# Finer-grained weight loading in the mixer and convolution stages, and a re-pipelined hidden-layer path with a new down-projection layout in the expert stage

A Trainium2 kernel in raw Bass, reviewed for correctness before it was run.

## The reference

~~~python
import jax, jax.numpy as jnp
from jax import lax
import numpy as np
D_MODEL = 1024
BATCH = 1
SEQ = 2048
DEPTH = 1
HEAD_DIM = D_MODEL // 16
CONV_HEADS = 8
FFT_GROUPS = 8
CONV_CH = CONV_HEADS * HEAD_DIM
FFT_CH = FFT_GROUPS * HEAD_DIM
MIX_WIDTH = CONV_CH + FFT_CH
MIX_HEADS = CONV_HEADS + FFT_GROUPS
IN_COLS = 3 * CONV_CH + FFT_CH
CONV_K = 3
MEM_LEN = 256
XA_HEADS = 4
XA_HEAD_DIM = D_MODEL // XA_HEADS
N_GROUPS = 4
EXPERTS_PER_GROUP = 8
N_EXPERTS = N_GROUPS * EXPERTS_PER_GROUP
TOP_K = 2
D_EXPERT = D_MODEL // 2
ROUTE_BLOCK = 128
EPS = 1e-6
kernel_name = "hybrid_conv_fourier_xattn_hmoe_encoder"
def rmsnorm(x, g):
    xf = x.astype(jnp.float32)
    y = xf * lax.rsqrt(jnp.mean(xf * xf, axis=-1, keepdims=True) + EPS)
    return (y * g.astype(jnp.float32)).astype(x.dtype)
def parallel_mixer(h, w_in, conv_w, conv_b, head_norm_g, w_out):
    B, S, _ = h.shape
    u = h @ w_in
    b_gate, c_gate, v, u_f = jnp.split(u, [CONV_CH, 2 * CONV_CH, 3 * CONV_CH], axis=-1)
    z = lax.conv_general_dilated(
        c_gate * v, conv_w[:, None, :], window_strides=(1,),
        padding=[(CONV_K // 2, CONV_K // 2)],
        dimension_numbers=("NWC", "WIO", "NWC"),
        feature_group_count=CONV_CH) + conv_b
    y_conv = (b_gate * z).reshape(B, S, CONV_HEADS, HEAD_DIM)
    uf = u_f.reshape(B, S, FFT_GROUPS, HEAD_DIM).astype(jnp.float32)
    y_fft = jnp.fft.fftn(uf, axes=(1, 3), norm="ortho").real.astype(h.dtype)
    heads = jnp.concatenate([y_conv, y_fft], axis=2)
    heads = rmsnorm(heads, head_norm_g)
    return heads.reshape(B, S, MIX_WIDTH) @ w_out
def memory_cross_attention(h, m, w_q, w_kv, w_o):
    B, S, _ = h.shape
    q = (h @ w_q).reshape(B, S, XA_HEADS, XA_HEAD_DIM)
    k, v = jnp.split(m @ w_kv, 2, axis=-1)
    k = k.reshape(B, -1, XA_HEADS, XA_HEAD_DIM)
    v = v.reshape(B, -1, XA_HEADS, XA_HEAD_DIM)
    s = jnp.einsum("bqhd,bkhd->bhqk", q, k).astype(jnp.float32) * (XA_HEAD_DIM ** -0.5)
    p = jax.nn.softmax(s, axis=-1).astype(v.dtype)
    o = jnp.einsum("bhqk,bkhd->bqhd", p, v).reshape(B, S, D_MODEL)
    return o @ w_o
def hierarchical_moe(h, w_rg, b_rg, w_re, b_re, w_gate, w_up, w_down):
    B, S, D = h.shape
    T = B * S
    hf = h.reshape(T, D)
    g_prob = jax.nn.softmax((hf @ w_rg).astype(jnp.float32) + b_rg.astype(jnp.float32), axis=-1)
    g_idx = jnp.argmax(g_prob, axis=-1).astype(jnp.int32)
    g_w = jnp.take_along_axis(g_prob, g_idx[:, None], axis=-1)
    e_logits = ((hf @ w_re).astype(jnp.float32) + b_re.astype(jnp.float32)).reshape(T, N_GROUPS, EXPERTS_PER_GROUP)
    e_logits = jnp.take_along_axis(e_logits, g_idx[:, None, None], axis=1)[:, 0]
    e_prob = jax.nn.softmax(e_logits, axis=-1)
    top_p, top_e = lax.top_k(e_prob, TOP_K)
    gate = (g_w * top_p / jnp.sum(top_p, axis=-1, keepdims=True)).reshape(-1)
    eid = (g_idx[:, None] * EXPERTS_PER_GROUP + top_e.astype(jnp.int32)).reshape(-1)
    tok = jnp.arange(T * TOP_K, dtype=jnp.int32) // TOP_K
    order = jnp.argsort(eid)
    se = eid[order]
    counts = jnp.bincount(eid, length=N_EXPERTS)
    starts = jnp.cumsum(counts) - counts
    padded = (counts + ROUTE_BLOCK - 1) // ROUTE_BLOCK * ROUTE_BLOCK
    pend = jnp.cumsum(padded)
    pstart = pend - padded
    dest = pstart[se] + jnp.arange(T * TOP_K, dtype=jnp.int32) - starts[se]
    n_blk = -(-(T * TOP_K + N_EXPERTS * ROUTE_BLOCK) // ROUTE_BLOCK)
    P = n_blk * ROUTE_BLOCK
    slot_tok = jnp.zeros((P,), jnp.int32).at[dest].set(tok[order])
    slot_w = jnp.zeros((P,), jnp.float32).at[dest].set(gate[order])
    blk_start = jnp.arange(n_blk, dtype=pend.dtype) * ROUTE_BLOCK
    blk_e = jnp.minimum(jnp.searchsorted(pend, blk_start, side="right"), N_EXPERTS - 1)
    xs = hf[slot_tok].reshape(n_blk, ROUTE_BLOCK, D)
    def expert_block(args):
        xb, e = args
        a = xb @ w_gate[e]
        b = xb @ w_up[e]
        return (jax.nn.silu(a) * b) @ w_down[e]
    ys = lax.map(expert_block, (xs, blk_e)).reshape(P, D)
    out = jnp.zeros((T, D), h.dtype).at[slot_tok].add(ys * slot_w[:, None].astype(ys.dtype))
    return out.reshape(B, S, D)
def setup_inputs(seed: int = 0) -> dict:
    key = jax.random.key(seed)
    ks = jax.random.split(key, 24)
    L, D = DEPTH, D_MODEL
    nrm = jax.random.normal
    f32 = jnp.float32
    def gain(k, shape):
        return jnp.ones(shape, f32) + 0.01 * nrm(k, shape, f32)
    return {
        "x": nrm(ks[0], (BATCH, SEQ, D), f32),
        "mem": nrm(ks[1], (BATCH, MEM_LEN, D), f32),
        "norm_mix_g": gain(ks[2], (L, D)),
        "w_in": nrm(ks[3], (L, D, IN_COLS), f32) * D ** -0.5,
        "conv_w": nrm(ks[4], (L, CONV_K, CONV_CH), f32) * CONV_K ** -0.5,
        "conv_b": 0.01 * nrm(ks[5], (L, CONV_CH), f32),
        "head_norm_g": gain(ks[6], (L, MIX_HEADS, HEAD_DIM)),
        "w_out": nrm(ks[7], (L, MIX_WIDTH, D), f32) * MIX_WIDTH ** -0.5,
        "norm_xa_g": gain(ks[8], (L, D)),
        "norm_mem_g": gain(ks[9], (L, D)),
        "w_q": nrm(ks[10], (L, D, D), f32) * D ** -0.5,
        "w_kv": nrm(ks[11], (L, D, 2 * D), f32) * D ** -0.5,
        "w_o": nrm(ks[12], (L, D, D), f32) * D ** -0.5,
        "norm_ffn_g": gain(ks[13], (L, D)),
        "w_route_group": nrm(ks[14], (L, D, N_GROUPS), f32) * D ** -0.5,
        "b_route_group": 0.01 * nrm(ks[15], (L, N_GROUPS), f32),
        "w_route_expert": nrm(ks[16], (L, D, N_EXPERTS), f32) * D ** -0.5,
        "b_route_expert": 0.01 * nrm(ks[17], (L, N_EXPERTS), f32),
        "w_gate": nrm(ks[18], (L, N_EXPERTS, D, D_EXPERT), f32) * D ** -0.5,
        "w_up": nrm(ks[19], (L, N_EXPERTS, D, D_EXPERT), f32) * D ** -0.5,
        "w_down": nrm(ks[20], (L, N_EXPERTS, D_EXPERT, D), f32) * D_EXPERT ** -0.5,
        "final_norm_g": gain(ks[21], (D,)),
    }
def reference(x, mem, norm_mix_g, w_in, conv_w, conv_b, head_norm_g, w_out,
              norm_xa_g, norm_mem_g, w_q, w_kv, w_o,
              norm_ffn_g, w_route_group, b_route_group, w_route_expert, b_route_expert,
              w_gate, w_up, w_down, final_norm_g):
    for l in range(DEPTH):
        x = x + parallel_mixer(rmsnorm(x, norm_mix_g[l]), w_in[l], conv_w[l], conv_b[l],
                               head_norm_g[l], w_out[l])
        x = x + memory_cross_attention(rmsnorm(x, norm_xa_g[l]), rmsnorm(mem, norm_mem_g[l]),
                                       w_q[l], w_kv[l], w_o[l])
        x = x + hierarchical_moe(rmsnorm(x, norm_ffn_g[l]), w_route_group[l], b_route_group[l],
                                 w_route_expert[l], b_route_expert[l],
                                 w_gate[l], w_up[l], w_down[l])
    return rmsnorm(x, final_norm_g)
_drawn_inputs = setup_inputs
def setup_inputs(seed=0):
    import zlib
    import numpy as np
    out = dict(_drawn_inputs(seed))
    spreads = {}
    factors = {'norm_mix_g': 3.113,
     'conv_b': 4.075,
     'head_norm_g': 3.75,
     'norm_xa_g': 8.0,
     'norm_mem_g': 8.0,
     'norm_ffn_g': 3.655,
     'b_route_group': 26.094,
     'b_route_expert': 5.471,
     'final_norm_g': 30.19}
    for name, (base, spread) in spreads.items():
        noise = np.random.default_rng([zlib.crc32(name.encode()), seed]).standard_normal(out[name].shape)
        drawn = base * np.exp(spread * noise) if base else spread * noise
        out[name] = __import__('jax').numpy.asarray(drawn.astype(out[name].dtype))
    for name, factor in factors.items():
        out[name] = (out[name] * factor).astype(out[name].dtype)
    return out
~~~

## The kernel before

This version passed the check below.

Parts that the change does not touch are left out, as marked.

~~~python
from contextlib import ExitStack
import numpy as np
import concourse.bass as bass
from concourse import mybir
F32 = mybir.dt.float32
F32R = mybir.dt.float32r
BF16 = mybir.dt.bfloat16
I32 = mybir.dt.int32
U32 = mybir.dt.uint32
ALU = mybir.AluOpType
ACT = mybir.ActivationFunctionType
AX_X = mybir.AxisListType.X
P = 128
D = 1024
S = 2048
KT = D // P
NT = S // P
HD = 64
CONV = 512
CT = CONV // P
FFT = 512
FG = FFT // HD
NA = HD // 2 + 1
NB = HD // 2 - 1
WA, WB = FG * NA, FG * NB
R16 = S // P
MEM = 256
XH = 4
XD = D // XH
NG, EG = 4, 8
NE = NG * EG
DE = D // 2
EPS = 1e-6
NBLK = 64
NCOL = NBLK + S // P
BIG = 1e30
BANK = 512
# ... lines 38 to 60 left out
def fourier_front(nc, io, scratch):
    ctx = ExitStack()
    with ctx:
        sb = lambda name, shape, dt=F32: ctx.enter_context(nc.sbuf_tensor("ff_" + name, shape, dt))
        ps = lambda name, shape, dt=F32: ctx.enter_context(nc.psum_tensor("ff_" + name, shape, dt))
        sem = lambda name: nc.alloc_semaphore(name="ff_" + name)
# ... lines 67 to 146 left out
        def _(act):
# ... lines 148 to 159 left out
            def front(t, u):
# ... lines 161 to 166 left out
                for h in range(2):
# ... lines 168 to 170 left out
                    act.activation(xT_hi[:, u, 4 * h:4 * h + 4].rearrange("p k n -> p (k n)"), pT[:, h],
                                   ACT.Copy).then_inc(s_xh, 1)
            def back(t, u):
                act.wait_ge(s_u, t + 1)
                act.wait_ge(s_rs, t + 1)
                if not is_first(t, 2):
                    act.wait_ge(s_z, 2 * t - 2)
                act.activation(u_hi[:, u], pU[:, u], ACT.Identity, scale=rstd[:, u:u + 1]).then_inc(s_uh, 1)
            def ending(t, u):
                for c in range(2):
                    act.wait_ge(s_z, 2 * t + c + 1)
                    if not is_first(t, 2) and c == 0:
                        act.wait_ge(s_o[u], landed(t, u) - 16)
                    act.activation(z[:, u, c, 0], pZ[:, c], ACT.Copy).then_inc(s_zh, 1)
                act.wait_ge(s_zh, 2 * t + 2)
                act.wait_ge(s_zl, 2 * t + 2)
# ... lines 187 to 200 left out
        def _(dve):
            dve.memset(eps[:], EPS).then_inc(s_eps, 1)
            dve.wait_ge(s_c, 32)
            for c in range(FFT // P):
                dve.wait_ge(s_wsh, c + 1)
                dve.tensor_tensor(wt_lo[:, c], wraw[:, c], wt_hi[:, c], ALU.subtract).then_inc(s_wsl, 1)
            for m in range(KT):
                dve.wait_ge(s_wfh, m + 1)
# ... lines 209 to 216 left out
            def front(t, u):
# ... lines 218 to 222 left out
                for h in range(2):
                    dve.wait_ge(s_xh, 2 * t + h + 1)
                    dve.tensor_tensor(xT_lo[:, u, 4 * h:4 * h + 4].rearrange("p k n -> p (k n)"), pT[:, h],
                                      xT_hi[:, u, 4 * h:4 * h + 4].rearrange("p k n -> p (k n)"),
                                      ALU.subtract).then_inc(s_xl, 1)
            def back(t, u):
                dve.wait_ge(s_uh, t + 1)
                dve.wait_ge(s_rs, t + 1)
                dve.scalar_tensor_tensor(u_lo[:, u], pU[:, u], rstd[:, u:u + 1], u_hi[:, u],
                                         ALU.mult, ALU.subtract).then_inc(s_ul, 1)
            def ending(t, u):
                for c in range(2):
                    dve.wait_ge(s_zh, 2 * t + c + 1)
                    dve.tensor_tensor(z[:, u, c, 1], pZ[:, c], z[:, u, c, 0], ALU.subtract).then_inc(s_zl, 1)
            front(0, 0)
            def step(i, u):
# ... lines 239 to 246 left out
        def _(pe):
# ... lines 248 to 258 left out
            def transposes(t, u):
                pe.wait_ge(s_x[u], landed(t, u))
                for h in range(2):
# ... lines 262 to 266 left out
                    last.then_inc(s_T, 1)
            def project(t, u, half):
                if half == 0:
                    pe.wait_ge(s_xl, 2 * t + 2)
# ... lines 271 to 298 left out
def fourier_back(nc, io, scratch, yT, w_hi, w_lo):
    ctx = ExitStack()
    with ctx:
        sb = lambda name, shape, dt=F32: ctx.enter_context(nc.sbuf_tensor("fb_" + name, shape, dt))
        ps = lambda name, shape, dt=F32: ctx.enter_context(nc.psum_tensor("fb_" + name, shape, dt))
        sem = lambda name: nc.alloc_semaphore(name="fb_" + name)
# ... lines 305 to 338 left out
        def _(sp):
            sp.dma_start(ident[:], io["ident"]).then_inc(s_c, 16)
            sp.dma_start(gain[:], io["head_norm_g"]).then_inc(s_c, 16)
            def tile(t, u):
                if not is_first(t, 2):
                    sp.wait_ge(s_Y, t - 1)
                sp.dma_start(words(z[:, u].rearrange("p c h f -> p (c h f)")),
                             zt[bass.ds(t, 1)].rearrange("o q n -> (o q) n")).then_inc(s_zi[u], 16)
            tiles2(sp, NT, tile)
        @block.gpsimd
        def _(pool):
            pool.dma_start(dft[:], io["dft16"].rearrange("c h p k -> p c h k")).then_inc(s_d, 16)
            pool.dma_start(wraw[:], io["w_out"].rearrange("(k p) d -> p k d", p=P)).then_inc(s_w, 16)
        @block.scalar
        def _(act):
            act.wait_ge(s_c, 32)
            act.wait_ge(s_eps, 1)
            def tile(t, u):
                act.wait_ge(s_Y, t + 1)
                if not is_first(t, 2):
                    act.wait_ge(s_yn, t - 1)
                act.activation(yb[:, u], pY[:, u, WA:], ACT.Copy)
                act.activation(y[:, u, :, 0:NA:NA - 1],
                               pY[:, u, 0:WA].rearrange("p (g c) -> p g c", c=NA)[:, :, 0:NA:NA - 1],
                               ACT.Copy).then_inc(s_yb, 1)
            def deviation(t, u):
                act.wait_ge(s_ss, t + 1)
                act.activation(ms[:, u], ss[:, u], ACT.Sqrt, scale=1.0 / HD, bias=eps[:]).then_inc(s_sd, 1)
            def turned(t, u):
                act.wait_ge(s_T, t + 1)
                act.activation(yT[:, 0].rearrange("p j (k b a) -> p j k b a", b=NT, a=8)[:, :, :, bass.ds(t, 1), :]
                               .rearrange("p j k o a -> p j k (o a)"),
                               pT[:, u].rearrange("p (j a k) -> p j k a", j=CT, a=8), ACT.Copy).then_inc(s_th, 1)
            def weights(k):
                one = lambda x: x[:, bass.ds(k, 1)].rearrange("p o d -> p (o d)")
                act.activation(one(w_hi), one(wraw), ACT.Identity, scale=gain[:, bass.ds(k, 1)]).then_inc(s_wh, 1)
            tile(0, 0)
            deviation(0, 0)
            tile(1, 1)
            turned(0, 0)
            deviation(1, 1)
            act.wait_ge(s_w, 16)
            with act.Fori(1, NT // 2) as i:
                tile(2 * i, 0)
                turned(2 * i - 1, 1)
                deviation(2 * i, 0)
                weights(i - 1)
                tile(2 * i + 1, 1)
                turned(2 * i, 0)
                deviation(2 * i + 1, 1)
            turned(NT - 1, 1)
            weights(NT // 2 - 1)
        @block.vector
        def _(dve):
# ... lines 393 to 410 left out
            def turned(t, u):
# ... lines 412 to 414 left out
                dve.tensor_tensor(view(1), pT[:, u].rearrange("p (j a k) -> p j k a", j=CT, a=8), view(0),
                                  ALU.subtract).then_inc(s_tl, 1)
            def weights(k):
                dve.wait_ge(s_wh, k + 1)
# ... lines 419 to 437 left out
        def _(pe):
            pe.wait_ge(s_c, 32)
            pe.wait_ge(s_d, 16)
            def tile(t, u):
# ... lines 442 to 445 left out
                for (lo, hi, terms) in ((0, WA, ((0, 0), (2, 1))), (WA, FFT, ((0, 1), (1, 0)))):
                    for n, (m, c) in enumerate(terms):
                        last = mm3(pe, pY[:, u, lo:hi], dft[:, m, 0], dft[:, m, 1], zc(c, 0, lo, hi), zc(c, 1, lo, hi),
                                   n == 0, n == 1)
                last.then_inc(s_Y, 1)
            def turned(t, u):
                pe.wait_ge(s_yn, t + 1)
# ... lines 453 to 467 left out
def conv_half(nc, io, scratch):
    CH = BANK
    NCH = S // CH
    QT = CH // P
    ctx = ExitStack()
    with ctx:
        sb = lambda name, shape, dt=F32: ctx.enter_context(nc.sbuf_tensor("cv_" + name, shape, dt))
        ps = lambda name, shape, dt=F32: ctx.enter_context(nc.psum_tensor("cv_" + name, shape, dt))
        sem = lambda name: nc.alloc_semaphore(name="cv_" + name)
# ... lines 477 to 482 left out
        with nc.sbuf_tensor("cv_wraw", [P, 2, 3 * CONV], F32) as wraw:
# ... lines 484 to 522 left out
        H = [(hT_hi, hT_lo), (hN_hi, hN_lo)]
        @block.sync
        def _(sp):
            sp.dma_start(ident[:], io["ident"]).then_inc(s_c, 16)
            sp.dma_start(ones[:], io["head_mean"]).then_inc(s_c, 16)
            sp.dma_start(gain[:], io["norm_mix_g"]).then_inc(s_c, 16)
# ... lines 529 to 532 left out
            for k in range(KT):
                if k >= 2:
                    sp.wait_ge(s_wl, k - 1)
                sp.dma_start(wraw[:, k % 2], io["w_conv"][k * P:(k + 1) * P, :]).then_inc(s_w[k % 2], 16)
                if k in (1, 2):
                    sp.wait_ge(s_T, 2 * k)
                    sp.dma_start(xs[:, k - 1], xt[k + 1]).then_inc(s_x[k - 1], 16)
            with sp.Fori(2, NT // 2) as i:
                for u in range(2):
                    sp.wait_ge(s_T, 4 * i + 2 * u - 2)
                    sp.dma_start(xs[:, u], xt[bass.ds(2 * i + u, 1)].rearrange("o p d -> (o p) d")).then_inc(s_x[u], 16)
        @block.gpsimd
        def _(pool):
# ... lines 546 to 553 left out
        def _(act):
# ... lines 555 to 564 left out
            def turned(t):
                n, q = t // QT, t % QT
                for h in range(2):
# ... lines 568 to 570 left out
                    act.activation(H[n % 2][0][:, 4 * h:4 * h + 4, q * P:(q + 1) * P],
                                   pT[:, h].rearrange("p (k n) -> p k n", k=4), ACT.Copy).then_inc(s_Th, 1)
            def weights(k):
                act.wait_ge(s_w[k % 2], 16 * (k // 2) + 16)
                act.activation(w_hi[:, k], wraw[:, k % 2], ACT.Identity, scale=gain[:, k:k + 1]).then_inc(s_wh, 1)
            def norm(idx):
                act.wait_ge(s_M, idx + 1)
# ... lines 578 to 581 left out
                if idx >= 1:
                    act.wait_ge(s_o, 16 * idx)
                act.activation(yo[:, 0], yc[:, idx % 2], ACT.Copy).then_inc(s_yh, 1)
            statistics(0, 0)
            for k in range(KT):
# ... lines 587 to 591 left out
            for n in range(NCH):
                for j in range(CT):
                    idx = 4 * n + j
                    act.wait_ge(s_C, idx + 1)
                    if idx >= 1:
                        act.wait_ge(s_p, idx)
                    act.activation(cs[:], pC[:], ACT.Copy).then_inc(s_cs, 1)
                    if n + 1 < NCH:
                        statistics(4 * (n + 1) + j, j % 2)
                        turned(4 * (n + 1) + j)
                    act.wait_ge(s_B, idx + 1)
                    if n >= 1:
                        act.wait_ge(s_car, idx - 3)
                    act.activation(bb[:, j, 1:CH + 1], pB[:], ACT.Copy).then_inc(s_bb, 1)
                    if idx >= 1:
                        norm(idx - 1)
# ... lines 608 to 612 left out
            act.wait_ge(s_o, 16 * 4 * NCH)
            act.activation(yo[:, 0, 0:CT], yc[:, 0, 0:CT], ACT.Copy).then_inc(s_yh, 1)
            act.wait_ge(s_yh, 4 * NCH + 1)
            act.wait_ge(s_yl, 4 * NCH + 1)
# ... lines 617 to 621 left out
        def _(dve):
# ... lines 623 to 632 left out
            def turned(t):
                n, q = t // QT, t % QT
                for h in range(2):
                    dve.wait_ge(s_Th, 2 * t + h + 1)
                    dve.tensor_tensor(H[n % 2][1][:, 4 * h:4 * h + 4, q * P:(q + 1) * P],
                                      pT[:, h].rearrange("p (k n) -> p k n", k=4),
                                      H[n % 2][0][:, 4 * h:4 * h + 4, q * P:(q + 1) * P],
                                      ALU.subtract).then_inc(s_Tl, 1)
            def weights(k):
                dve.wait_ge(s_wh, k + 1)
                dve.scalar_tensor_tensor(w_lo[:, k], wraw[:, k % 2], gain[:, k:k + 1], w_hi[:, k],
                                         ALU.mult, ALU.subtract).then_inc(s_wl, 1)
            def convolve(n, j):
                idx = 4 * n + j
# ... lines 647 to 665 left out
            def norm(idx):
# ... lines 667 to 669 left out
                ins = dve.tensor_tensor(yc[:, idx % 2], yc[:, idx % 2], sd[:], ALU.mult)
                ins.then_inc(s_yn, 1)
                dve.wait_ge(s_yn, idx + 1)
                dve.wait_ge(s_yh, idx + 1)
                dve.tensor_tensor(yo[:, 1], yc[:, idx % 2], yo[:, 0], ALU.subtract).then_inc(s_yl, 1)
                dve.sem_inc(s_rd, 1)
            statistics(0, 0)
# ... lines 677 to 706 left out
            dve.wait_ge(s_yh, 4 * NCH + 1)
            dve.tensor_tensor(yo[:, 1, w], yc[:, 0, w], yo[:, 0, w], ALU.subtract).then_inc(s_yl, 1)
        @block.tensor
        def _(pe):
# ... lines 711 to 718 left out
                                            xs[:, t % 2, (4 * h + k) * P:(4 * h + k + 1) * P], ident[:])
                    last.then_inc(s_T, 1)
            def mean(idx, width=CH):
                pe.wait_ge(s_sq, idx + 1)
                if idx >= 1:
                    pe.wait_ge(s_sd, idx)
                pe.matmul(pM[:, 0:width], lhsT=ones[:], rhs=sq[:, 0:width], start=True, stop=True).then_inc(s_M, 1)
            for t in range(QT):
                turned(t)
            pe.wait_ge(s_wl, KT)
            for n in range(NCH):
                hh, hl = H[n % 2]
                pe.wait_ge(s_Tl, 8 * (n + 1))
                for j in range(CT):
                    idx = 4 * n + j
                    for g, bank, done in ((1, pC, s_C), (2, pV, s_V), (0, pB, s_B)):
                        if idx >= 1:
                            pe.wait_ge(*{0: (s_bb, idx), 1: (s_cs, idx), 2: (s_p, idx)}[g])
                        c0 = g * CONV + j * P
                        for k in range(KT):
                            last = mm3(pe, bank[:], w_hi[:, k, c0:c0 + P], w_lo[:, k, c0:c0 + P], hh[:, k], hl[:, k],
                                       k == 0, k == KT - 1)
                        last.then_inc(done, 1)
                        if g == 1 and idx >= 1:
                            mean(idx - 1)
                        if g == 2 and n + 1 < NCH:
                            turned(4 * (n + 1) + j)
            mean(4 * NCH - 1)
            mean(4 * NCH, CT)
def mixer_out(nc, io, scratch, yT, w_hi, w_lo):
    ctx = ExitStack()
    with ctx:
        sb = lambda name, shape, dt=F32: ctx.enter_context(nc.sbuf_tensor("mo_" + name, shape, dt))
        ps = lambda name, shape, dt=F32: ctx.enter_context(nc.psum_tensor("mo_" + name, shape, dt))
        sem = lambda name: nc.alloc_semaphore(name="mo_" + name)
# ... lines 754 to 768 left out
        def _(sp):
            def tile(t, u):
                if not is_first(t, 2):
                    sp.wait_ge(s_O, t - 1)
                sp.dma_start(words(yt[:, u].rearrange("p k h t -> p (k h) t")),
                             yTv[:, :, bass.ds(t * P + 1, P)]).then_inc(s_y[u], 16)
            tiles2(sp, NT, tile)
        @block.scalar
        def _(act):
            def take(t, u):
                act.activation(ft[:, u], yT[:, :, :, bass.ds(t * P, P)], ACT.Copy).then_inc(s_f, 1)
            def store(t, u):
                act.wait_ge(s_a, t + 1)
                act.dma_start(x1t[bass.ds(t, 1)].rearrange("o p d -> (o p) d"), x1[:, u]).then_inc(s_o[u], 16)
            take(0, 0)
            take(1, 1)
# ... lines 785 to 794 left out
        def _(pool):
            def tile(t, u):
                if not is_first(t, 2):
                    pool.wait_ge(s_a, t - 1)
                pool.dma_start(xs[:, u], xt[bass.ds(t, 1)].rearrange("o p d -> (o p) d")).then_inc(s_x[u], 16)
            tiles2(pool, NT, tile)
        @block.vector
# ... lines 802 to 823 left out
def attention_tables(nc, io, G, VW):
    ctx = ExitStack()
    with ctx:
        sb = lambda name, shape, dt=F32: ctx.enter_context(nc.sbuf_tensor("at_" + name, shape, dt))
        ps = lambda name, shape, dt=F32: ctx.enter_context(nc.psum_tensor("at_" + name, shape, dt))
        sem = lambda name: nc.alloc_semaphore(name="at_" + name)
# ... lines 830 to 855 left out
        LOTS = [("w_kv", i) for i in range(2 * KT)] + [(w, i) for w in ("w_q", "w_o") for i in range(2 * XH)]
        NL = len(LOTS)
        block = ctx.enter_context(nc.Block())
        @block.sync
        def _(sp):
            sp.dma_start(ident[:], io["ident"]).then_inc(s_c, 16)
            sp.dma_start(gain_m[:], io["norm_mem_g"]).then_inc(s_c, 16)
            sp.dma_start(gain_q[:], io["norm_xa_g"]).then_inc(s_c, 16)
            for t in range(2):
                sp.dma_start(xs[:, t], mt[t]).then_inc(s_x[t], 16)
            for n, (w, i) in enumerate(LOTS):
                if n < 2:
                    sp.wait_ge(s_T, 2 * n + 2)
                else:
                    sp.wait_ge(s_wl, n - 1)
                sp.dma_start(wraw[:, n % 2], io[w][i]).then_inc(s_w[n % 2], 16)
        @block.scalar
        def _(act):
# ... lines 874 to 888 left out
            def split(n):
                act.wait_ge(s_w[n % 2], 16 * (n // 2 + 1))
                act.activation(w_hi[:, n % 2], wraw[:, n % 2], ACT.Copy).then_inc(s_wh, 1)
            split(0)
            for n, (w, i) in enumerate(LOTS):
                if n + 1 < NL:
                    split(n + 1)
                for m in range({"w_kv": 1, "w_q": 4, "w_o": 2}[w]):
                    c = counts[w]
                    counts[w] += 1
                    if w == "w_kv":
                        act.wait_ge(s_A, c + 1)
                        act.activation(kv_hi[:, c], pA[:, c % 2, 0:MEM], ACT.Copy).then_inc(s_Ah, 1)
                    elif w == "w_q":
                        act.wait_ge(s_G, c + 1)
# ... lines 904 to 906 left out
                    else:
                        act.wait_ge(s_W, c + 1)
                        k, n2 = 2 * (i // 2) + m, i % 2
                        act.activation(VW[0][:, k, n2 * BANK:(n2 + 1) * BANK], pW[:, c % 2], ACT.Copy).then_inc(s_Wh, 1)
        @block.vector
        def _(dve):
# ... lines 913 to 998 left out
def attention(nc, io, scratch, G, VW, logits):
    ctx = ExitStack()
    with ctx:
        sb = lambda name, shape, dt=F32: ctx.enter_context(nc.sbuf_tensor("xa_" + name, shape, dt))
        ps = lambda name, shape, dt=F32: ctx.enter_context(nc.psum_tensor("xa_" + name, shape, dt))
        sem = lambda name: nc.alloc_semaphore(name="xa_" + name)
        NR = NG + NE
# ... lines 1006 to 1085 left out
        def _(act):
            act.wait_ge(s_c, 64)
            act.wait_ge(s_eps, 1)
            act.activation(r_hi[:], rraw[:], ACT.Copy).then_inc(s_rs0, 1)
            def high(k, t, dst, used):
                for h in range(2):
# ... lines 1092 to 1094 left out
                    act.activation(dst[:, 4 * h:4 * h + 4].rearrange("p k n -> p (k n)"), pT[:, h],
                                   ACT.Copy).then_inc(s_h[k], 1)
            def statistics(t, u, src, ss, sd, s_sq, s_sd, s_rs):
                act.activation(junk[:], src[:, u], ACT.Square, accum_out=ss[:, u:u + 1]).then_inc(s_sq, 1)
# ... lines 1099 to 1129 left out
        def _(dve):
            dve.memset(eps[:], EPS).then_inc(s_eps, 1)
            dve.wait_ge(s_c, 64)
            dve.wait_ge(s_rs0, 1)
            dve.tensor_tensor(r_lo[:], rraw[:], r_hi[:], ALU.subtract).then_inc(s_rs0, 1)
            def low(k, t, hi, lo):
                for h in range(2):
                    dve.wait_ge(s_h[k], 2 * t + h + 1)
                    cut = lambda x: x[:, 4 * h:4 * h + 4].rearrange("p k n -> p (k n)")
                    dve.tensor_tensor(cut(lo), pT[:, h], cut(hi), ALU.subtract).then_inc(s_l[k], 1)
            def step(i, u, on):
                if on(i - 2):
# ... lines 1142 to 1186 left out
        def _(pe):
            pe.wait_ge(s_c, 64)
            pe.wait_ge(s_rs0, 2)
            def turn(k, t, src, before):
                for h in range(2):
# ... lines 1192 to 1196 left out
                    last.then_inc(s_T[k], 1)
            def product(out, hi, lo, W, n):
                for k in range(KT):
                    last = mm3(pe, out[:, n], hi[:, k], lo[:, k], W[0][:, k, n * BANK:(n + 1) * BANK],
                               W[1][:, k, n * BANK:(n + 1) * BANK], k == 0, k == KT - 1)
                return last
            def step(i, u, on):
# ... lines 1204 to 1207 left out
                if on(i):
# ... lines 1209 to 1211 left out
                    product(pS, t_hi, t_lo, G, 0)
                    product(pS, t_hi, t_lo, G, 1).then_inc(s_S, 1)
                if on(i - 2):
                    pe.wait_ge(s_h3, i - 1)
# ... lines 1216 to 1225 left out
                if on(i - 1):
                    product(pV, p_hi, p_lo, VW, 1).then_inc(s_V, 1)
                if on(i - 2):
                    pe.wait_ge(s_l["h"], 2 * i - 2)
                    if not is_first(i - 2, 1):
                        pe.wait_ge(s_L, i - 2)
                    for k in range(KT):
                        last = mm3(pe, pR[:, 0:NR], h_hi[:, k], h_lo[:, k], r_hi[:, k], r_lo[:, k], k == 0, k == KT - 1)
                    last.then_inc(s_R, 1)
            schedule(pe, step)
NCK = 6
CW = 4 * DE
def weight_chunk(io, e, c):
    w = io[("w_gate", "w_gate", "w_up", "w_up", "w_down", "w_down")[c]]
    return w[bass.ds(e, 1)].rearrange("o (p c) n -> (o p) (c n)", p=P)[:, c % 2 * CW:(c % 2 + 1) * CW]
def routing(nc, io, logits, slot_tok, slot_w, slot_of, first_block, last_block, n_blocks, all_blocks, raw, w_hi):
    ctx = ExitStack()
    with ctx:
        sb = lambda name, shape, dt=F32: ctx.enter_context(nc.sbuf_tensor("ro_" + name, shape, dt))
        ps = lambda name, shape, dt=F32: ctx.enter_context(nc.psum_tensor("ro_" + name, shape, dt))
        sem = lambda name: nc.alloc_semaphore(name="ro_" + name)
        NP = 2 * NT
        count = sb("count", [P, P])
        tri = sb("tri", [P, P])
# ... lines 1250 to 1274 left out
        s_c, s_st, s_d, s_ex = sem("const"), sem("steps"), sem("differences"), sem("exp")
        s_M, s_R, s_oh, s_S = sem("M"), sem("ranks"), sem("onehots"), sem("slots")
        s_w = [sem("w%d" % c) for c in range(NCK)]
        block = ctx.enter_context(nc.Block())
        @block.sync
        def _(sp):
            for dst, src in ((count, "count"), (tri, "tri"), (ones, "ones"), (before, "before"), (token, "token")):
                sp.dma_start(dst[:], io[src]).then_inc(s_c, 16)
            for c in range(NCK):
                sp.dma_start(raw[:, c], weight_chunk(io, 0, c)).then_inc(s_w[c], 16)
        @block.scalar
        def _(act):
            act.wait_ge(s_d, 1)
            act.activation(ex4[:], d4[:], ACT.Exp).then_inc(s_ex, 1)
            act.wait_ge(s_d, 2)
            act.activation(e2[:], m2[:], ACT.Exp).then_inc(s_ex, 1)
            for c in range(NCK):
                act.wait_ge(s_w[c], 16)
                act.activation(w_hi[:, c], raw[:, c], ACT.Copy)
        @block.tensor
# ... lines 1295 to 1307 left out
        def _(dve):
# ... lines 1309 to 1318 left out
            st.done(dve.tensor_reduce(gm[:], lg, AX_X, ALU.max))
            dve.tensor_tensor(d4[:], lg, wide(gm[:], NG), ALU.subtract).then_inc(s_d, 1)
            st.done(dve.tensor_tensor(tg[:], lg, wide(gm[:], NG), ALU.is_equal))
            first_of(tg[:], NG, gi[:])
# ... lines 1323 to 1336 left out
            first_of(oh[:, 1], NE, ei[:])
            dve.tensor_tensor(m2[:], m2[:], m1[:], ALU.subtract).then_inc(s_d, 1)
            st.done(dve.tensor_tensor(M[:], oh[:, 0], oh[:, 1], ALU.add))
            st.done(dve.memset(Mb[:, 0], 0.0))
# ... lines 1341 to 1385 left out
def experts(nc, io, scratch, slot_tok, slot_w, first_block, last_block, n_blocks, all_blocks, raw, w_hi):
    ctx = ExitStack()
    with ctx:
        sb = lambda name, shape, dt=F32: ctx.enter_context(nc.sbuf_tensor("ex_" + name, shape, dt))
        ps = lambda name, shape, dt=F32: ctx.enter_context(nc.psum_tensor("ex_" + name, shape, dt))
        sem = lambda name: nc.alloc_semaphore(name="ex_" + name)
        HT = DE // P
# ... lines 1393 to 1396 left out
        xT_hi = sb("xT_hi", [P, KT, P], F32R)
        xT_lo = sb("xT_lo", [P, KT, P], F32R)
        sil = sb("sil", [P, DE])
        hm = sb("hm", [P, DE])
        hT_hi = sb("hT_hi", [P, HT, P], F32R)
        hT_lo = sb("hT_lo", [P, HT, P], F32R)
        y = sb("y", [P, D])
        zero = sb("zero", [P, D])
        warm = sb("warm", [P, 1])
        pG, pU = ps("pG", [P, BANK]), ps("pU", [P, BANK])
        pT = ps("pT", [P, 2, BANK])
        pHa, pHb = ps("pHa", [P, BANK]), ps("pHb", [P, BANK])
        pD = ps("pD", [P, 2, BANK])
        s_c, s_warm, s_zero, s_fill = sem("const"), sem("warm"), sem("zero"), sem("filled")
        s_w = [sem("w%d" % c) for c in range(NCK)]
        s_hi, s_lo = sem("w_hi"), sem("w_lo")
        s_row, s_asked, s_x = sem("row"), sem("asked"), sem("rows")
        s_T, s_xh, s_xl = sem("T"), sem("xT_hi"), sem("xT_lo")
        s_G, s_U, s_sil, s_hm = sem("gate"), sem("up"), sem("silu"), sem("hidden")
        s_TH, s_hh, s_hl = sem("TH"), sem("hT_hi"), sem("hT_lo")
        s_D, s_y, s_yo, s_stored = sem("down"), sem("y"), sem("y_out"), sem("all_stored")
# ... lines 1418 to 1429 left out
            with eng.Fori(0, NE - 1) as e:
                expert(e, True)
            expert(NE - 1, False)
        @block.sync
        def _(sp):
            sp.dma_start(ident[:], io["ident"]).then_inc(s_c, 16)
            def load(e):
                for c in range(NCK):
                    sp.wait_ge(s_lo, NCK * e - NCK + c + 1)
                    sp.dma_start(raw[:, c], weight_chunk(io, e, c)).then_inc(s_w[c], 16)
            with sp.Fori(1, NE // 2) as e:
                load(e)
            sp.wait_ge(s_zero, 1)
            used = sp.value_load(all_blocks[0:1, 0:1], min_val=NE, max_val=NBLK - 1)
            with sp.Fori(used, NBLK) as b:
                sp.dma_start(ysr[bass.ds(b, 1)].rearrange("o p d -> (o p) d"), zero[:]).then_inc(s_fill, 16)
            with sp.Fori(NE // 2, NE) as e:
                load(e)
            unused = sp.value_load(all_blocks[0:1, 1:2], min_val=1, max_val=NBLK - NE)
# ... lines 1449 to 1451 left out
        def _(pool):
            def gather(b):
                pool.tensor_copy(row[:], slot_tok[:, bass.ds(b, 1)]).then_inc(s_row, 1)
                pool.wait_ge(s_row, b + 1)
                pool.sem_inc(s_asked, 1)
# ... lines 1457 to 1466 left out
        def _(act):
            def high(e, c):
                act.wait_ge(s_w[c], 16 * e)
                act.activation(w_hi[:, c], raw[:, c], ACT.Copy).then_inc(s_hi, 1)
            def turned(b, h):
                act.wait_ge(s_T, 2 * b + h + 1)
                act.activation(xT_hi[:, 4 * h:4 * h + 4].rearrange("p k n -> p (k n)"), pT[:, h], ACT.Copy).then_inc(s_xh, 1)
            act.sem_inc(s_sil, 1)
            act.sem_inc(s_y, 1)
            act.dma_start(y[:, 0:P], io["ident"]).then_inc(s_yo, 16)
            act.wait_ge(s_c, 16)
            act.activation(warm[:], ident[:, 0:1], ACT.Silu).then_inc(s_warm, 1)
            for h in range(2):
                turned(0, h)
            def body(b, e, last, more):
                act.wait_ge(s_G, b + 1)
                act.wait_ge(s_hm, b + 1)
                act.activation(sil[:], pG[:], ACT.Silu).then_inc(s_sil, 1)
                if last and more:
                    high(e + 1, 0)
                    high(e + 1, 1)
                act.wait_ge(s_U, b + 1)
                turned(b + 1, 0)
                act.wait_ge(s_D, b + 1)
                for h in range(2):
                    act.wait_ge(s_TH, 2 * b + h + 1)
                    act.activation(flat(hT_hi, h), (pHa, pHb)[h][:, 0:2 * P], ACT.Copy).then_inc(s_hh, 1)
                turned(b + 1, 1)
                if last and more:
                    high(e + 1, 2)
                    high(e + 1, 3)
                act.wait_ge(s_D, b + 2)
                act.wait_ge(s_yo, 16 * b + 16)
                act.activation(y[:], pD[:].rearrange("p a b -> p (a b)"), ACT.Identity,
                               scale=slot_w[:, bass.ds(b, 1)]).then_inc(s_y, 1)
                act.wait_ge(s_y, b + 2)
                act.dma_start(ysr[bass.ds(b, 1)].rearrange("o p d -> (o p) d"), y[:]).then_inc(s_yo, 16)
                if last and more:
                    high(e + 1, 4)
# ... lines 1506 to 1511 left out
        def _(dve):
            def low(e, c):
                if not is_first(e, 1):
                    dve.wait_ge(s_hi, NCK * e - NCK + c + 1)
                dve.tensor_tensor(w_lo[:, c], raw[:, c], w_hi[:, c], ALU.subtract).then_inc(s_lo, 1)
            def turned(b, h):
                dve.wait_ge(s_xh, 2 * b + h + 1)
                cut = lambda x: x[:, 4 * h:4 * h + 4].rearrange("p k n -> p (k n)")
                dve.tensor_tensor(cut(xT_lo), pT[:, h], cut(xT_hi), ALU.subtract).then_inc(s_xl, 1)
            dve.sem_inc(s_hm, 1)
            dve.sem_inc(s_hl, 2)
            for c in range(NCK):
                low(0, c)
            for h in range(2):
                turned(0, h)
            def body(b, e, last, more):
                if last and more:
                    low(e + 1, 0)
                dve.wait_ge(s_sil, b + 2)
                dve.wait_ge(s_U, b + 1)
                dve.tensor_tensor(hm[:], sil[:], pU[:], ALU.mult).then_inc(s_hm, 1)
                turned(b + 1, 0)
                for h in range(2):
                    dve.wait_ge(s_hh, 2 * b + h + 1)
                    dve.tensor_tensor(flat(hT_lo, h), (pHa, pHb)[h][:, 0:2 * P], flat(hT_hi, h), ALU.subtract).then_inc(s_hl, 1)
                turned(b + 1, 1)
                if last and more:
                    for c in range(1, NCK):
                        low(e + 1, c)
            each_block(dve, body)
        @block.tensor
        def _(pe):
            pe.sem_inc(s_D, 1)
            pe.wait_ge(s_c, 16)
            def turn(b, h):
                pe.wait_ge(s_x, 16 * b + 16)
                rows = xg[:].rearrange("p (q c) -> p q c", c=KT)
                for k in range(4):
                    ins = pe.transpose(pT[:, h, k * P:(k + 1) * P], rows[:, :, 4 * h + k], ident[:])
                ins.then_inc(s_T, 1)
            for h in range(2):
                turn(0, h)
            def body(b, e, last, more):
                wh = w_hi[:].rearrange("p k (c n) -> p (k c) n", n=DE)
                wl = w_lo[:].rearrange("p k (c n) -> p (k c) n", n=DE)
                pe.wait_ge(s_xl, 2 * b + 2)
                pe.wait_ge(s_lo, NCK * e + 2)
                pe.wait_ge(s_sil, b + 1)
                for k in range(KT):
                    ins = mm3(pe, pG[:], xT_hi[:, k], xT_lo[:, k], wh[:, k], wl[:, k], k == 0, k == KT - 1)
                ins.then_inc(s_G, 1)
                pe.wait_ge(s_lo, NCK * e + 4)
                pe.wait_ge(s_hm, b + 1)
                for k in range(KT):
                    ins = mm3(pe, pU[:], xT_hi[:, k], xT_lo[:, k], wh[:, KT + k], wl[:, KT + k], k == 0, k == KT - 1)
                ins.then_inc(s_U, 1)
                turn(b + 1, 0)
                pe.wait_ge(s_hm, b + 2)
                hc = hm[:].rearrange("p (q c) -> p q c", c=HT)
                for h in range(2):
                    pe.wait_ge(s_hl, 2 * b + h + 1)
                    for k in range(2):
                        ins = pe.transpose((pHa, pHb)[h][:, k * P:(k + 1) * P], hc[:, :, 2 * h + k], ident[:])
                    ins.then_inc(s_TH, 1)
                turn(b + 1, 1)
                pe.wait_ge(s_lo, NCK * e + 6)
                pe.wait_ge(s_y, b + 1)
                wh = w_hi[:, 4:6].rearrange("p k (c n) -> p (k c) n", n=D)
                wl = w_lo[:, 4:6].rearrange("p k (c n) -> p (k c) n", n=D)
                for n in range(2):
                    cut = slice(n * BANK, (n + 1) * BANK)
                    for k in range(HT):
                        if n == 0 and k % 2 == 0:
                            pe.wait_ge(s_hl, 2 * b + k // 2 + 3)
                        ins = mm3(pe, pD[:, n], hT_hi[:, k], hT_lo[:, k], wh[:, k, cut], wl[:, k, cut], k == 0, k == HT - 1)
                ins.then_inc(s_D, 1)
            each_block(pe, body)
def combine(nc, io, scratch, slot_of, out):
    ctx = ExitStack()
    with ctx:
        sb = lambda name, shape, dt=F32: ctx.enter_context(nc.sbuf_tensor("co_" + name, shape, dt))
        sem = lambda name: nc.alloc_semaphore(name="co_" + name)
# ... lines 1594 to 1757 left out
def build(nc, io, out):
    dram = lambda name, *shape: nc.dram_tensor(name, shape, F32).ap()
# ... lines 1760 to 1766 left out
    sb = lambda ctx, name, shape, dt=F32: ctx.enter_context(nc.sbuf_tensor(name, shape, dt))
# ... lines 1768 to 1772 left out
    with ExitStack() as kept:
# ... lines 1774 to 1781 left out
        with ExitStack() as ctx:
            G = [sb(ctx, "G_" + h, [P, KT, XH * MEM], F32R) for h in ("hi", "lo")]
            VW = [sb(ctx, "VW_" + h, [P, KT, D], F32R) for h in ("hi", "lo")]
# ... lines 1785 to 1792 left out
def kernel(**inputs):
# ... lines 1794 to 1797 left out
    io = {k: nc.dram_tensor("in_" + k, v.shape, mybir.dt.from_np(v.dtype), kind="ExternalInput").ap()
          for k, v in arrays.items()}
    out = nc.dram_tensor("out", (S, D), F32, kind="ExternalOutput").ap()
# ... lines 1801 to 1804 left out
~~~

## The change

The change lets work start earlier. `w_out` is fetched in eight row blocks paced by the Fourier tiles, and the convolution's first product waits for each weight slice as it needs it rather than for all of them. In the expert stage the up-projection is split into two 256-column halves in separate PSUM banks, so the hidden product and its transposes overlap the second half. `w_down` is loaded in `(k p)` row order so that the hidden transposes read contiguous columns.

~~~diff
--- before.py
+++ after.py
@@ -347,9 +347,13 @@
             tiles2(sp, NT, tile)
         @block.gpsimd
         def _(pool):
             pool.dma_start(dft[:], io["dft16"].rearrange("c h p k -> p c h k")).then_inc(s_d, 16)
-            pool.dma_start(wraw[:], io["w_out"].rearrange("(k p) d -> p k d", p=P)).then_inc(s_w, 16)
+            for k in range(KT):
+                pool.wait_ge(s_Y, 2 * k + 1)
+                if k:
+                    pool.wait_ge(s_w, 16 * k)
+                pool.dma_start(wraw[:, k], io["w_out"][k * P:(k + 1) * P, :]).then_inc(s_w, 16)
         @block.scalar
         def _(act):
             act.wait_ge(s_c, 32)
             act.wait_ge(s_eps, 1)
@@ -369,16 +373,16 @@
                 act.activation(yT[:, 0].rearrange("p j (k b a) -> p j k b a", b=NT, a=8)[:, :, :, bass.ds(t, 1), :]
                                .rearrange("p j k o a -> p j k (o a)"),
                                pT[:, u].rearrange("p (j a k) -> p j k a", j=CT, a=8), ACT.Copy).then_inc(s_th, 1)
             def weights(k):
+                act.wait_ge(s_w, 16 * k + 16)
                 one = lambda x: x[:, bass.ds(k, 1)].rearrange("p o d -> p (o d)")
                 act.activation(one(w_hi), one(wraw), ACT.Identity, scale=gain[:, bass.ds(k, 1)]).then_inc(s_wh, 1)
             tile(0, 0)
             deviation(0, 0)
             tile(1, 1)
             turned(0, 0)
             deviation(1, 1)
-            act.wait_ge(s_w, 16)
             with act.Fori(1, NT // 2) as i:
                 tile(2 * i, 0)
                 turned(2 * i - 1, 1)
                 deviation(2 * i, 0)
@@ -724,9 +728,8 @@
                     pe.wait_ge(s_sd, idx)
                 pe.matmul(pM[:, 0:width], lhsT=ones[:], rhs=sq[:, 0:width], start=True, stop=True).then_inc(s_M, 1)
             for t in range(QT):
                 turned(t)
-            pe.wait_ge(s_wl, KT)
             for n in range(NCH):
                 hh, hl = H[n % 2]
                 pe.wait_ge(s_Tl, 8 * (n + 1))
                 for j in range(CT):
@@ -735,8 +738,10 @@
                         if idx >= 1:
                             pe.wait_ge(*{0: (s_bb, idx), 1: (s_cs, idx), 2: (s_p, idx)}[g])
                         c0 = g * CONV + j * P
                         for k in range(KT):
+                            if idx == 0 and g == 1:
+                                pe.wait_ge(s_wl, k + 1)
                             last = mm3(pe, bank[:], w_hi[:, k, c0:c0 + P], w_lo[:, k, c0:c0 + P], hh[:, k], hl[:, k],
                                        k == 0, k == KT - 1)
                         last.then_inc(done, 1)
                         if g == 1 and idx >= 1:
@@ -1235,10 +1240,14 @@
             schedule(pe, step)
 NCK = 6
 CW = 4 * DE
 def weight_chunk(io, e, c):
-    w = io[("w_gate", "w_gate", "w_up", "w_up", "w_down", "w_down")[c]]
-    return w[bass.ds(e, 1)].rearrange("o (p c) n -> (o p) (c n)", p=P)[:, c % 2 * CW:(c % 2 + 1) * CW]
+    w = io[("w_gate", "w_up", "w_down")[c // 2]][bass.ds(e, 1)]
+    if c < 4:
+        return w.rearrange("o (p k) n -> (o p) k n", p=P)[:, c % 2 * 4:(c % 2 + 1) * 4]
+    return w.rearrange("o (k p) n -> (o p) k n", p=P)[:, c % 2 * 2:(c % 2 + 1) * 2]
+def chunk_place(raw, c):
+    return raw[:, c].rearrange("p (k n) -> p k n", k=4 if c < 4 else 2)
 def routing(nc, io, logits, slot_tok, slot_w, slot_of, first_block, last_block, n_blocks, all_blocks, raw, w_hi):
     ctx = ExitStack()
     with ctx:
         sb = lambda name, shape, dt=F32: ctx.enter_context(nc.sbuf_tensor("ro_" + name, shape, dt))
@@ -1280,9 +1289,9 @@
         def _(sp):
             for dst, src in ((count, "count"), (tri, "tri"), (ones, "ones"), (before, "before"), (token, "token")):
                 sp.dma_start(dst[:], io[src]).then_inc(s_c, 16)
             for c in range(NCK):
-                sp.dma_start(raw[:, c], weight_chunk(io, 0, c)).then_inc(s_w[c], 16)
+                sp.dma_start(chunk_place(raw, c), weight_chunk(io, 0, c)).then_inc(s_w[c], 16)
         @block.scalar
         def _(act):
             act.wait_ge(s_d, 1)
             act.activation(ex4[:], d4[:], ACT.Exp).then_inc(s_ex, 1)
@@ -1402,11 +1411,12 @@
         hT_lo = sb("hT_lo", [P, HT, P], F32R)
         y = sb("y", [P, D])
         zero = sb("zero", [P, D])
         warm = sb("warm", [P, 1])
-        pG, pU = ps("pG", [P, BANK]), ps("pU", [P, BANK])
+        pG = ps("pG", [P, BANK])
+        pU = [ps("pUa", [P, BANK]), ps("pUb", [P, BANK])]
         pT = ps("pT", [P, 2, BANK])
-        pHa, pHb = ps("pHa", [P, BANK]), ps("pHb", [P, BANK])
+        pH = ps("pH", [P, BANK])
         pD = ps("pD", [P, 2, BANK])
         s_c, s_warm, s_zero, s_fill = sem("const"), sem("warm"), sem("zero"), sem("filled")
         s_w = [sem("w%d" % c) for c in range(NCK)]
         s_hi, s_lo = sem("w_hi"), sem("w_lo")
@@ -1435,9 +1445,9 @@
             sp.dma_start(ident[:], io["ident"]).then_inc(s_c, 16)
             def load(e):
                 for c in range(NCK):
                     sp.wait_ge(s_lo, NCK * e - NCK + c + 1)
-                    sp.dma_start(raw[:, c], weight_chunk(io, e, c)).then_inc(s_w[c], 16)
+                    sp.dma_start(chunk_place(raw, c), weight_chunk(io, e, c)).then_inc(s_w[c], 16)
             with sp.Fori(1, NE // 2) as e:
                 load(e)
             sp.wait_ge(s_zero, 1)
             used = sp.value_load(all_blocks[0:1, 0:1], min_val=NE, max_val=NBLK - 1)
@@ -1477,21 +1487,23 @@
             act.wait_ge(s_c, 16)
             act.activation(warm[:], ident[:, 0:1], ACT.Silu).then_inc(s_warm, 1)
             for h in range(2):
                 turned(0, h)
+            def hidden(b, h):
+                act.wait_ge(s_TH, 2 * b + h + 1)
+                act.activation(flat(hT_hi, h), pH[:, 0:2 * P], ACT.Copy).then_inc(s_hh, 1)
             def body(b, e, last, more):
                 act.wait_ge(s_G, b + 1)
-                act.wait_ge(s_hm, b + 1)
+                act.wait_ge(s_hm, 2 * b + 2)
                 act.activation(sil[:], pG[:], ACT.Silu).then_inc(s_sil, 1)
                 if last and more:
                     high(e + 1, 0)
                     high(e + 1, 1)
-                act.wait_ge(s_U, b + 1)
+                act.wait_ge(s_D, b + 1)
+                hidden(b, 0)
+                act.wait_ge(s_U, 2 * b + 2)
                 turned(b + 1, 0)
-                act.wait_ge(s_D, b + 1)
-                for h in range(2):
-                    act.wait_ge(s_TH, 2 * b + h + 1)
-                    act.activation(flat(hT_hi, h), (pHa, pHb)[h][:, 0:2 * P], ACT.Copy).then_inc(s_hh, 1)
+                hidden(b, 1)
                 turned(b + 1, 1)
                 if last and more:
                     high(e + 1, 2)
                     high(e + 1, 3)
@@ -1517,24 +1529,30 @@
             def turned(b, h):
                 dve.wait_ge(s_xh, 2 * b + h + 1)
                 cut = lambda x: x[:, 4 * h:4 * h + 4].rearrange("p k n -> p (k n)")
                 dve.tensor_tensor(cut(xT_lo), pT[:, h], cut(xT_hi), ALU.subtract).then_inc(s_xl, 1)
-            dve.sem_inc(s_hm, 1)
+            dve.sem_inc(s_hm, 2)
             dve.sem_inc(s_hl, 2)
             for c in range(NCK):
                 low(0, c)
             for h in range(2):
                 turned(0, h)
+            def product(b, h):
+                dve.wait_ge(s_U, 2 * b + h + 1)
+                half = slice(h * 2 * P, (h + 1) * 2 * P)
+                dve.tensor_tensor(hm[:, half], sil[:, half], pU[h][:, 0:2 * P], ALU.mult).then_inc(s_hm, 1)
+            def hidden(b, h):
+                dve.wait_ge(s_hh, 2 * b + h + 1)
+                dve.tensor_tensor(flat(hT_lo, h), pH[:, 0:2 * P], flat(hT_hi, h), ALU.subtract).then_inc(s_hl, 1)
             def body(b, e, last, more):
+                dve.wait_ge(s_sil, b + 2)
+                product(b, 0)
                 if last and more:
                     low(e + 1, 0)
-                dve.wait_ge(s_sil, b + 2)
-                dve.wait_ge(s_U, b + 1)
-                dve.tensor_tensor(hm[:], sil[:], pU[:], ALU.mult).then_inc(s_hm, 1)
+                hidden(b, 0)
+                product(b, 1)
                 turned(b + 1, 0)
-                for h in range(2):
-                    dve.wait_ge(s_hh, 2 * b + h + 1)
-                    dve.tensor_tensor(flat(hT_lo, h), (pHa, pHb)[h][:, 0:2 * P], flat(hT_hi, h), ALU.subtract).then_inc(s_hl, 1)
+                hidden(b, 1)
                 turned(b + 1, 1)
                 if last and more:
                     for c in range(1, NCK):
                         low(e + 1, c)
@@ -1560,21 +1578,28 @@
                 for k in range(KT):
                     ins = mm3(pe, pG[:], xT_hi[:, k], xT_lo[:, k], wh[:, k], wl[:, k], k == 0, k == KT - 1)
                 ins.then_inc(s_G, 1)
                 pe.wait_ge(s_lo, NCK * e + 4)
-                pe.wait_ge(s_hm, b + 1)
-                for k in range(KT):
-                    ins = mm3(pe, pU[:], xT_hi[:, k], xT_lo[:, k], wh[:, KT + k], wl[:, KT + k], k == 0, k == KT - 1)
-                ins.then_inc(s_U, 1)
+                def up(h, k):
+                    cut = slice(h * 2 * P, (h + 1) * 2 * P)
+                    return mm3(pe, pU[h][:, 0:2 * P], xT_hi[:, k], xT_lo[:, k], wh[:, KT + k, cut], wl[:, KT + k, cut],
+                               k == 0, k == KT - 1)
+                def turn_hidden(h):
+                    pe.wait_ge(s_hm, 2 * b + h + 3)
+                    pe.wait_ge(s_hl, 2 * b + h + 2)
+                    for k in range(2):
+                        ins = pe.transpose(pH[:, k * P:(k + 1) * P], hm[:, (2 * h + k) * P:(2 * h + k + 1) * P], ident[:])
+                    ins.then_inc(s_TH, 1)
+                for h in range(2):
+                    pe.wait_ge(s_hm, 2 * b + h + 1)
+                    for k in range(KT):
+                        if h == 1 and k == KT // 2:
+                            turn_hidden(0)
+                        ins = up(h, k)
+                    ins.then_inc(s_U, 1)
                 turn(b + 1, 0)
-                pe.wait_ge(s_hm, b + 2)
-                hc = hm[:].rearrange("p (q c) -> p q c", c=HT)
-                for h in range(2):
-                    pe.wait_ge(s_hl, 2 * b + h + 1)
-                    for k in range(2):
-                        ins = pe.transpose((pHa, pHb)[h][:, k * P:(k + 1) * P], hc[:, :, 2 * h + k], ident[:])
-                    ins.then_inc(s_TH, 1)
                 turn(b + 1, 1)
+                turn_hidden(1)
                 pe.wait_ge(s_lo, NCK * e + 6)
                 pe.wait_ge(s_y, b + 1)
                 wh = w_hi[:, 4:6].rearrange("p k (c n) -> p (k c) n", n=D)
                 wl = w_lo[:, 4:6].rearrange("p k (c n) -> p (k c) n", n=D)
~~~

## The check

The check is the build for the chip, then a run in the instruction-level simulator with its race detector on. The run must end, and the outputs must be finite and agree with the reference within bounds. The ways it can end:

A. it passes
B. a data race: two accesses to the same memory (SBUF, PSUM or DRAM) that nothing orders, a PSUM bank conflict among them
C. a semaphore race: a wait that different increments can meet, or an increment or clear that is not ordered with a wait and can change what the wait sees
D. deadlock or hang: instructions wait on each other for ever, whether the build finds the cycle, the simulator stops, or the run times out
E. NaN or inf turns up in an output or on the way
F. wrong values: finite, but they differ from the reference by more than the check allows
G. a read of memory that was never written or still holds another tile's data, or an access out of bounds
H. the build refuses the kernel: no space, an operand or instruction that the hardware rules do not allow, or a check of the builder such as low-precision accumulation
I. the chip stops the program with an error

## The review, before the run

**Expert semaphores.** After block b, `s_U` is 2b+2. `s_hm` starts at 2 and reaches 2b+3 and 2b+4. `s_TH` and `s_hh` reach 2b+1 and 2b+2. `s_hl` starts at 2 and reaches 2b+3 and 2b+4. Each is incremented by one engine in program order, so each wait names one increment.

**`pU`.** PE waits `s_hm >= 2b+h+1` before writing `pU[h]`, which is `product(b-1, h)`. For b=0, `dve.sem_inc(s_hm, 2)` covers both halves. DVE reads `pU[0]` while PE fills `pU[1]`, but each is a full `[P, BANK]` tensor, so the banks differ.

**`pH`, now one bank for both halves.**
- `turn_hidden(0)` waits `s_hl >= 2b+2`, which is `hidden(b-1, 1)` on DVE.
- `turn_hidden(1)` waits `s_hl >= 2b+3`, which is `hidden(b, 0)`.
- DVE's `hidden` waits on `s_hh`, so ACT's read is covered too.

**Open accumulation group.** `turn_hidden(0)` runs between k=3 and k=4 of the `pU[1]` group. The Trainium skill's PSUM page limits a first-matmul clear to the bank written. The transposes write `pH`, so the partial sum survives.

**`sil`, `hm`, `hT`, `xT`.**
- Silu of block b waits `s_hm >= 2b+2`, so both products of block b-1 have read `sil`.
- `product(b+1, h)` waits on `s_U`, which PE raises after the transposes that read the old `hm`.
- `hidden(b, 0)` on ACT follows `act.wait_ge(s_D, b + 1)`, so the previous down product has finished with `hT_hi`. DVE inherits that order.
- `turned(b + 1, 0)` follows `act.wait_ge(s_U, 2 * b + 2)`, so all up matmuls have read `xT_hi`.

**Deadlock trace of one block.** Gate, silu, up half 0 and `product(b,0)` lead to `turn_hidden(0)` and `hidden(b,0)` on ACT and then DVE. Up half 1 leads to `product(b,1)`. Both `turn` calls precede `turn_hidden(1)`, and they need only the gather and the earlier `s_xl >= 2b+2`. `low(e + 1, 0)` after `product(b, 0)` waits for `high(e + 1, 0)`, which ACT issues straight after silu. No cycle appears.

**Weight overwrites.** `high` for chunks 0 and 1 follows `s_G`. Chunks 2 and 3 follow `s_U >= 2b+2`, and chunk 4 follows `s_D >= b+2`. `low` follows `s_hi`.

**Layout.** Gate and up keep row `8p+k`, matching `rows[:, :, 4 * h + k]`. Down now has row `128k+p`, matching `hm[:, (2 * h + k) * P:...]`. Chunks 4 and 5 hold k=0,1 and k=2,3, which the `(k c)` view reads in order. Both loaders, in `routing` and `experts`, use `chunk_place`, with 4·512 = 2·1024 = 2048 = `CW`.

**PSUM space.** 1+2+2+1+2 = 8 banks, as before.

**`w_out` load.** Pool waits `s_w >= 16 * k` before DMA k, so two DMAs never fill one count. That avoids the shared-semaphore trap on the skill's DMA page. ACT waits `16 * k + 16` for k=0..6 in the loop and 128 at the end, which equals 8·16. DMA k needs `s_Y >= 2k+1`. In trip i, ACT has already passed `s_Y >= 2i+1`, above the 2i-1 that k=i-1 needs. The last wait is 15 of 16 tiles. The row blocks equal the old `(k p)` view.

**Convolution.** Group g=1 comes first, and at idx 0 it waits `s_wl >= k+1` up to 8 before `s_C` rises. ACT, DVE or PE work that reuses `wraw` space after the first product is therefore still ordered. Later groups inherit the full wait in PE order.

**Numerics.** The hi/lo split is unchanged; only the down product's summation order moves. `pH` and both `pU` halves are read only in columns 0:256, all of which are written.

**Least trusted place.** `w.rearrange("o (k p) n -> (o p) k n", p=P)` merges a size-one axis of stride 512·1024 with p of stride 1024, and the two do not nest. A strict merge would refuse it, but a count of one has no stride to honour and should be dropped. The hidden `pool` and `each_block` lines are a smaller doubt, if they wait on a recounted semaphore.

Chances: A 0.85, B 0.03, C 0.01, D 0.03, E 0.01, F 0.02, G 0.01, H 0.04, I 0.00.

Forecast: A

## The result

The version passed the check.

## Which parts matter

Each of these was run through the same check:

- the change without its part at lines 351 to 373 (from `pool.dma_start(wraw[:], io["w_out"].rearrange("(k p) d -> p k d", p=P)`) of the kernel before: failed with a data race ("RaceCondition: Single-core race (core 0) / READ(fb_wraw) without proper synchronization with prior op WRITE(fb_wraw) that updates fb_w to 16, but this READ only waited on fb_w >= 0 since its last clear or decrement (48 increments before that are not counted). The prior op is SDMA packets on SWDGE queue 0 (qPoolDynamic) engines 0,1,2,3,4,5,6,7,8,9,10,11,12,13,14,15 (#35 on engine 0). / Prior Instruction I-3725 :  PL DMACopy out=[dt.float32@fb_wraw_set:[[8192, 128], [1024, 8], [1, 1024]]] in=[dt.float32@in_w_out_set:[[1024, 128], [131072, 8], [1, 1024]]] q")

## Why

**`fb_wraw`, decided by a run.** The old ACT stream had a single `act.wait_ge(s_w, 16)` before its loop, for one DMA of all of `w_out`. The change deletes that wait and puts `act.wait_ge(s_w, 16 * k + 16)` inside `weights(k)`. The run without the part at lines 351 to 373 had the old single DMA, as the message's access pattern shows. It also had no new wait in `weights`, while the deletion further down stayed. It failed with a race: a READ of `fb_wraw` had waited only for "fb_w >= 0". So the wait in `weights` is now the one thing that orders the load before its readers. DVE's `weights` inherits it through `dve.wait_ge(s_wh, k + 1)`. The run reverted DMA and wait together, so it says nothing of the eight-way split or its pacing taken alone.

**Counts of that load.** ACT's loop runs i = 1..7, so k = 0..6, and `weights(NT // 2 - 1)` is k = 7. The last wait is 128, which eight DMAs of 16 reach exactly. `pool.wait_ge(s_w, 16 * k)` keeps one load in flight, so no later DMA can fill an earlier DMA's count. Without it, two DMAs in flight at once could share the semaphore (not run). The pacing wait `2 * k + 1` ends at 15, and PE raises `s_Y` 16 times. A `2 * k + 3` would ask for 17 and never be met (not run).

**Up-projection halves.** DVE reads `pU[0]` in `product(b, 0)` while PE fills `pU[1]`. They are separate `[P, BANK]` tensors. Two halves of one bank would put a read and a write on the same bank (not run). Merging `pHa` and `pHb` into `pH` pays for the extra bank: 1+2+2+1+2 = 8.

**The shared `pH`.** `turn_hidden` waits `s_hl >= 2 * b + h + 2`. `s_hl` starts at 2 and gains two per block. For h = 0 the wait therefore means DVE has finished `hidden(b-1, 1)`, and for h = 1 that it has finished `hidden(b, 0)`. DVE's read itself follows ACT's through `s_hh`. Other waits give the same order. For h = 0, PE has already waited for `s_hl` 2b+2 in the previous block's down product. For h = 1, the `s_hm` wait names `product(b, 1)`, which follows `hidden(b, 0)` in DVE's program order.

**Transposes inside an open group.** `turn_hidden(0)` is issued before k = 4 of the second up half. It writes `pH`, not the bank of `pU[1]`. The 256 unused columns of `pU[1]` would have been a bad home, since a write that clears flags clears them for the whole bank and the partial sum of k = 0..3 would be lost (not run).

**Waits in the block.** PE's wait for `s_hm >= 2b+3` inside half 1 needs `product(b, 0)`. That needs `s_U >= 2b+1`, raised after half 0, and the silu, which waits for the gate and the previous block's products and follows ACT's work for the previous block. On the printed lines nothing in that chain needs half 1 finished.

**Down-projection layout.** Old rows were 4p+k with columns 4q+k of `hm`. New rows are 128k+p with contiguous columns of `hm`. Both sides moved together, and both loaders use `chunk_place`. Changing one side alone would give finite wrong sums (not run).

**Convolution.** Group 1 is first at idx 0, so `pe.wait_ge(s_wl, k + 1)` reaches 8 before any later group, and later groups follow in PE order.

**Not settled.** Only one part was left out in a run. The other places rest on the code and on the whole version passing, and some lines of these streams (the gather, `each_block`) are not printed.

## On a chip

The simulator pass does not show that the finer loads save time. Each `w_out` DMA is now 512 KiB (128 × 1024 × 4 bytes), and the Trainium skill's DMA page gives a DMA issued from GpSimd a fixed cost of about 2 µs with half efficiency near 860 KB. No timing of this kernel is shown.

## The review in hindsight

The forecast was right. The deciding steps were the count of `s_hl` and `s_hm` from their starting value of 2, and the count of `s_w` against `16 * k + 16` up to 128. The one run with a part left out confirms that the wait in `weights` carries the order for `fb_wraw`.

Two small flaws remain. The review followed ACT's wait on `s_w` but did not say that the deleted `act.wait_ge(s_w, 16)` leaves it as the only order, nor that DVE's read of `wraw` hangs on `s_wh`. Its least trusted place, the `(o p)` merge with an axis of size one, was accepted by the build.

## What to carry to other kernels

When a coarse wait is removed and finer ones are added, check that every reader of the buffer, on every engine, has a path to the finer wait that covers the piece it reads; here the reverted part left a reader with no wait at all. When one load becomes several on one semaphore with a wait for each piece, check that only one is in flight or that each has its own semaphore. When a transpose or another matmul that clears flags is slotted into an open accumulation group, check that it writes another PSUM bank, or at least other 32-partition quadrants of that bank.
